# A change to a kernel

A Trainium2 kernel in raw Bass. Each change is traced through the code before it is run; then its result is given, and at the end why.

## The inputs

From the reference program:

~~~python
D_MODEL = 1024
BATCH = 1
SEQ = 512
DEPTH = 2
CHUNK = 64
N_A_LAYERS = DEPTH // 2
N_B_LAYERS = DEPTH - N_A_LAYERS
A_HEADS = 8
A_KEY_DIM = 128
A_VAL_DIM = D_MODEL // A_HEADS
A_FORGET_DIM = A_HEADS * A_KEY_DIM
A_IN_DIM = 2 * A_FORGET_DIM + 2 * D_MODEL
B_HEADS = 16
B_HEAD_DIM = D_MODEL // B_HEADS
B_DIM = B_HEADS * B_HEAD_DIM
B_PAST_CHUNKS = 8
B_BAND = (B_PAST_CHUNKS + 1) * CHUNK
REL_CLIP = 256
N_REL = REL_CLIP + CHUNK
FFN_DIM = -(-8 * D_MODEL // (3 * 256)) * 256
NORM_EPS = 1e-6
N_MOD = 6
MASK_VALUE = -1e30
MIN_FORGET = 1e-30
DEPTH_2 = 1
D_INNER = D_MODEL
M_WIDTH = D_INNER // 2
M_HEADS = 4
M_HEAD_DIM = M_WIDTH // M_HEADS
H_WIDTH = D_INNER - M_WIDTH
H_GROUPS = 8
HYENA_ORDER = 2
N_DIR = 2
CHUNK_2 = 128
FILTER_EMB = 33
FILTER_HIDDEN = 64
N_SIN = 3
DECAY_TARGET = 1e-2
FAST_DECAY_PCT = 0.3
SLOW_DECAY_PCT = 1.5
D_FF = 4 * D_MODEL
N_GATE = 2 * N_DIR * M_HEADS
EPS = 1e-6
OFF_MQ = 0
OFF_MK = OFF_MQ + M_WIDTH
OFF_HV = OFF_MK + M_WIDTH
def setup_inputs(seed=0):
    out = dict(first_inputs(seed))
    for name, value in second_inputs(seed + 1).items():
        if name != "x":
            out[name + "_2"] = value
    return out
def setup_inputs(seed=0):
    import zlib
    import numpy as np
    out = dict(_drawn_inputs(seed))
    spreads = {}
    factors = {'norm_mix': 6.774,
     'norm_ffn': 4.657,
     'a_out_norm': 7.838,
     'kv_norm': 8.0,
     'b_rel_bias': 2.927}
    for name, (base, spread) in spreads.items():
        noise = np.random.default_rng([zlib.crc32(name.encode()), seed]).standard_normal(out[name].shape)
        drawn = base * np.exp(spread * noise) if base else spread * noise
        out[name] = __import__('jax').numpy.asarray(drawn.astype(out[name].dtype))
    for name, factor in factors.items():
        out[name] = (out[name] * factor).astype(out[name].dtype)
    return out
~~~

## The kernel

This version passes the check below. Parts that the changes do not touch are left out, as marked.

~~~python
import math
from contextlib import ExitStack
import concourse.bass as bass
from concourse import mybir
F32 = mybir.dt.float32
F32R = mybir.dt.float32r
I8 = mybir.dt.int8
ALU = mybir.AluOpType
ACT = mybir.ActivationFunctionType
AX = mybir.AxisListType
P = 128
SEQ = 512
D = 1024
KC = D // P
TB = SEQ // P
SLOT = 2048
A_HEADS = 8
B_HEADS = 16
HD = D // B_HEADS
REL_CLIP = 256
CHUNK = 64
FFN = 2816
M_HEADS = 4
HW = 512
D_FF = 4 * D
FH = 64
FE = 33
NLEV = 7
EPS = 1e-6
MIN_FORGET = 1e-30
MASK_VALUE = -1e30
TWO_PI = 2 * math.pi
TWO_PI_HI = 6.28125
ROUND = 1.5 * 2.0**23
VEC_ORDER = [("c", 8), ("mod_b0", 48), ("kv_mod_b", 16), ("mod_b1", 48), ("norm_mix0", 8), ("norm_mix1", 8),
             ("norm_ffn0", 8), ("norm_ffn1", 8), ("kv_norm", 8), ("final_norm", 8), ("pre2", 8), ("post2", 8),
             ("mlp_pre2", 8), ("mlp_post2", 8), ("a_lb", 8), ("a_out_norm", 1), ("conv_w", 60), ("conv_b", 20),
             ("mlstm_norm", 4), ("hyena_norm", 4), ("filt_b", 3), ("filt_fr", 3), ("b_gates", 1)]
VEC = {}
_at = 0
for _n, _w in VEC_ORDER:
    VEC[_n] = (_at, _at + _w)
    _at += _w
NVEC = _at
FFN_CH = FFN // P
MLP_CH = D_FF // P
FFN_G = FFN_CH // 2
# ... lines 48 to 54 stand in the diff
    def w(label, n, mods=0):
        for i in range(n):
            s.append(("W", label, i))
            s.extend([("M",)] * mods)
    def one(label, i, mods=0):
        s.append(("W", label, i))
        s.extend([("M",)] * mods)
    s.extend([("M",)] * M_DIRECT)
    for i in range(4):
        one("spec", i)
    for idx, (label, i) in enumerate(A_SLOTS):
        one(label, i, 1 if 1 <= idx <= M_HOOKED else 0)
    w("wo0", 4)
# ... lines 68 to 74 stand in the diff
            if g < FFN_G:
                put("fi", 2 * g)
                put("fi", 2 * g + 1)
            if g:
                put("fo", g - 1)
    ffn("0")
    w("kk", 4, 1)
    for x in ("vv", "qq", "wo1"):
        w(x, 4)
    ffn("1")
    w("mgate", 1)
    w("mqk", 4)
    w("mv", 2)
    w("mo", 2)
    w("h2", 6)
    w("dft", 8)
    w("wo2", 4)
    for g in range(MLP_G + 1):
        if g < MLP_G:
            one("mi", g)
        if g:
            one("mout", g - 1)
    return s
A_SLOTS = [("p0", 0), ("p0", 1), ("v0", 0), ("v0", 1), ("p0", 2), ("g0", 0), ("p0", 3), ("p0", 4), ("v0", 2), ("v0", 3),
           ("p0", 5), ("p0", 6), ("g0", 1), ("p0", 7), ("g0", 2), ("g0", 3)]
HOOKS = 8
PAIR_STEPS = 10
HEAD_START = [16, 35, 46, 58, 70, 90, 101, 114, 125]
def plan_heads():
    at = {}
    for h in range(A_HEADS):
        first, gap = HEAD_START[h], HEAD_START[h + 1] - HEAD_START[h]
        for i in range(PAIR_STEPS + 1):
            at.setdefault(first + i * gap // (PAIR_STEPS + 1), []).append(("pair", h, i) if i < PAIR_STEPS else ("out", h, 0))
        out = first + PAIR_STEPS * gap // (PAIR_STEPS + 1)
        for later, kind in ((2, "columns"), (3, "diagonal"), (4, "spread"), (6, "result")):
            at.setdefault(out + later, []).append((kind, h, 0))
    return at
A_EVENTS = plan_heads()
A_PLACES = HOOKS * len(A_SLOTS)
A_LATE = [e for x in sorted(A_EVENTS) if x >= A_PLACES for e in A_EVENTS[x]]
def events_at(idx, hook):
    return A_EVENTS.get(idx * HOOKS + hook, [])
STREAM = plan_stream()
W_AT, W_LIST, M_BEFORE = {}, [], []
for _s in STREAM:
    if _s[0] == "W":
        W_AT[_s[1:]] = len(W_LIST)
        W_LIST.append(_s[1:])
    else:
        M_BEFORE.append(len(W_LIST))
W_STREAM = [s for s, item in enumerate(STREAM) if item[0] == "W"]
M_STREAM = [s for s, item in enumerate(STREAM) if item[0] == "M"]
NW = len(W_LIST)
NM = len(M_BEFORE)
NVMOD = NM // 4
# ... lines 131 to 138 stand in the diff
    count = {"act": 0, "dve": 0}
    events = [0]
    def out(label, n, who, share=1, slots=()):
        first.setdefault(label, len(ready))
        for i in range(n):
            if i % share == 0:
                count[who] += 1
            frees.append((who, count[who]))
            events[0] += 1
            ready.append(events[0])
            if slots and (i + 1) % (n // len(slots)) == 0:
                used[W_AT[slots[(i + 1) // (n // len(slots)) - 1]]] = events[0]
    def part(slot):
        events[0] += 1
        used[W_AT[slot]] = events[0]
    out("filt", 3, "dve")
    for o in (0, 1):
        out(f"taps{o}", 2 * TB, "dve")
        out(f"spec{o}", 4, "act", slots=[("spec", 2 * o)])
        out(f"spec{o}", 5, "act", slots=[("spec", 2 * o + 1)])
    for label, i in A_SLOTS:
        if label == "p0":
            out(f"zf{i}", 1, "act")
            out(f"q{i}", 1, "act", slots=[(label, i)])
        elif label == "g0":
            out(f"g{i}", 2, "act", slots=[(label, i)])
        elif i % 2 == 0:
            part((label, i))
        else:
            out(f"v{i // 2}", 4, "act", slots=[(label, i)])
    out("wo0", 8, "dve", slots=[("wo0", i) for i in range(4)])
    def ffn(layer):
        for g in range(FFN_G + 1):
            if g < FFN_G:
                for i in (2 * g, 2 * g + 1):
                    out(f"fi{layer}_{i}", 2, "dve", 2, [(f"fi{layer}", i)])
            if g:
                out(f"fo{layer}_{g - 1}", 8, "dve", 1, [(f"fo{layer}", g - 1)])
    ffn("0")
    out("kk", 8, "act", slots=[("kk", i) for i in range(4)])
    for i in (0, 1):
        part(("vv", 2 * i))
        out(f"vv{i}", 4, "act", slots=[("vv", 2 * i + 1)])
    out("qq", 8, "act", slots=[("qq", i) for i in range(4)])
    out("wo1", 8, "dve", slots=[("wo1", i) for i in range(4)])
    ffn("1")
    out("mgate", 1, "act", slots=[("mgate", 0)])
    out("mqk", 8, "dve", slots=[("mqk", i) for i in range(4)])
    part(("mv", 0))
    out("mv", 4, "act", slots=[("mv", 1)])
    out("mo", 4, "act", slots=[("mo", 0), ("mo", 1)])
    out("h2", 12, "dve", slots=[("h2", i) for i in range(6)])
    for o in (0, 1):
        for f in range(4):
            out(f"fa{o}_{f}", 1, "act", slots=[("dft", 4 * o)] if f == 3 else ())
            out(f"fb{o}_{f}", 1, "dve", slots=[("dft", 4 * o + 1)] if f == 3 else ())
        part(("dft", 4 * o + 2))
        out(f"iy{o}", 4, "dve", slots=[("dft", 4 * o + 3)])
    out("wo2", 8, "dve", slots=[("wo2", i) for i in range(4)])
    for g in range(MLP_G + 1):
        if g < MLP_G:
            out(f"mi{g}", 2, "dve", 1, [("mi", g)])
        if g:
            out(f"mout{g - 1}", 8, "dve", 1, [("mout", g - 1)])
    return first, ready, frees, used
FIRST, READY, FREES, USED = plan_outputs()
GRAM_PER_HEAD = 11
def gram_free(j):
    h, i = divmod(j, GRAM_PER_HEAD)
    return ("dve", NLEV * h + i + 1) if i < NLEV else ("act", (GRAM_PER_HEAD - NLEV) * h + i - NLEV + 1)
NORM = {"mix0": 0, "ffn0": 9, "kv": 10, "ffn1": 11, "final": 12, "pre2": 13, "post2": 14, "mlp_pre2": 15, "mlp_post2": 16}
MAIN = {"mix0": 0, "ffn0": 1, "kv": 2, "ffn1": 3, "final": 4, "pre2": 5, "post2": 6, "mlp_pre2": 7, "mlp_post2": 8}
U_SPEC, U_MIX0, U_YA, U_FFN0, U_KV, U_MIX1, U_O, U_FFN1, U_PRE2 = 0, 8, 16, 24, 32, 40, 48, 56, 64
U_Y = [72, 80]
U_MIX2, U_MLP = 88, 96
G_SPEC, G_FFN0, G_FFN1 = 0, 8, 8 + FFN_CH
G_Z = [8 + 2 * FFN_CH, 12 + 2 * FFN_CH]
G_MLP = 16 + 2 * FFN_CH
NG = 4
MRING = 6
FROM_NORM = {"mix0": 0, "ffn0": 8, "kv": 16, "mix1": 24, "ffn1": 32, "pre2": 40, "mlp_pre2": 48}
def build(nc, A, stop=None):
    hi_ring, raw_ring = 2, 3
    ctx = ExitStack()
    with ctx:
# ... lines 224 to 237 left out
        modc = sb("modc", [P, NVMOD * KC])
# ... lines 239 to 256 left out
        class Arena:
            def __init__(self, at=0):
                self.at = at
            def __call__(self, words):
                a = self.at
                self.at += words
                assert self.at <= pool_words, self.at
# ... lines 264 to 355 left out
        u_t, u_h, u_l = sem("u_t"), sem("u_h"), sem("u_l")
# ... lines 357 to 365 left out
        cv_y, cv_q, tr_done, tr_ev = (sem(x) for x in ("cv_y", "cv_q", "tr_done", "tr_ev"))
        ml_sum = sem("ml_sum")
        mg_q, mg_e, mg_l, mg_rows, mg_tr, mg_cc, mg_em = (
            sem(x) for x in ("mg_q", "mg_e", "mg_l", "mg_rows", "mg_tr", "mg_cc", "mg_em"))
        ml_mb, ml_a, ml_w, ml_m, ml_s, ml_p, ml_num, ml_nev, ml_den, ml_rd, ml_bc, ml_h, ml_sq, ml_bf = (
            sem(x) for x in ("ml_mb", "ml_a", "ml_w", "ml_m", "ml_s", "ml_p", "ml_num", "ml_nev", "ml_den", "ml_rd",
                             "ml_bc", "ml_h", "ml_sq", "ml_bf"))
        ml_col, ml_root, ml_diag, ml_nbc, ml_y = (sem(x) for x in ("ml_col", "ml_root", "ml_diag", "ml_nbc", "ml_y"))
        sp_in = [sem("sp_in0"), sem("sp_in1")]
        hy_y, hy_sq, hy_rs, hy_rt, hy_n, hy_tr, hy_yf = (
            sem(x) for x in ("hy_y", "hy_sq", "hy_rs", "hy_rt", "hy_n", "hy_tr", "hy_yf"))
        out_done = sem("out_done")
        block = ctx.enter_context(nc.Block())
        def vcol(name, i=0):
            return vec[:, VEC[name][0] + i:VEC[name][0] + i + 1]
        def vcols(name):
            return vec[:, VEC[name][0]:VEC[name][1]]
        def mcol(v, c):
            return modc[:, v * KC + c:v * KC + c + 1]
        def summed(m):
            return (m_hooked, M_STEPPED.index(m) + 1) if m < M_POOLED else (m_pooled, m - M_POOLED + 1)
        def free_of(n):
            who, value = FREES[n]
            return free[who], value
        def used(label, i):
            return USED[W_AT[(label, i)]]
        def released(n):
            names = {v: k for k, v in NORM.items()}
            if n not in names:
                return a_yd, n
            name = names[n]
            if name in ("final", "post2"):
                return h_upd, 8 if name == "final" else 16
            return u_t, FROM_NORM["mix1" if name == "kv" else name] + 8
        def finished(name, c):
            first = {"ffn0": "wo0", "kv": f"fo0_{FFN_G - 1}", "ffn1": "wo1", "final": f"fo1_{FFN_G - 1}", "post2": "wo2",
                     "mlp_post2": f"mout{MLP_G - 1}"}
            if name == "mix0":
                return x_in, 16
            if name in ("pre2", "mlp_pre2"):
                return h_upd, (0 if name == "pre2" else 8) + c + 1
            return free_of(FIRST[first[name]] + c)
        def left_half(ap, m):
            return ap.rearrange("p (n two m) -> p n two m", two=2, m=m)[:, :, 0, :]
        def right_half(ap, m):
            return ap.rearrange("p (n two m) -> p n two m", two=2, m=m)[:, :, 1, :]
        @block.sync
        def _(sp):
            sp.dma_start(vec[:, :], A["vec"]).then_inc(vec_in, 16)
            sp.dma_start(f_w1[0:FE, :], A["filt_w1"]).then_inc(filt_in, 16)
            sp.dma_start(f_z[0:FE, :], A["filt_z"]).then_inc(filt_in, 16)
            sp.dma_start(f_w2[0:FH, :, :], A["filt_w23"]).then_inc(filt_in, 16)
            where = []
            w = m = 0
            for s, item in enumerate(STREAM):
                if s >= raw_ring:
                    kind, n = where[s - raw_ring]
                    if kind == "W":
                        sp.wait_ge(lo_done, n + 1)
                    elif n < M_DIRECT and n not in M_STEPPED:
                        sp.wait_ge(mod_sum, n + 1)
                    else:
                        sp.wait_ge(*summed(n))
                if item[0] == "W":
                    src = A["wts"][W_SOURCE[w]]
                    where.append(("W", w))
                    w += 1
                else:
                    src = A["wts"][M_SOURCE + m]
                    where.append(("M", m))
                    m += 1
                sp.dma_start(raw[s % raw_ring][:, :], src).then_inc(raw_in[s % raw_ring], 16)
            sp.wait_ge(h_upd, 24)
            sp.dma_start(A["out"].rearrange("(c p) t -> p c t", p=P), H[:, :, :]).then_inc(out_done, 16)
            sp.wait_ge(out_done, 16)
        @block.gpsimd
        def _(pl):
            links = [0]
            def link(ins):
                ins.then_inc(plink, 1)
# ... lines 446 to 452 stand in the diff
                    pl.wait_ge(raw_in[s % raw_ring], 16 * (s // raw_ring + 1))
                    chunks = src[:, :].rearrange("p (k c) -> p k c", k=KC)
                    link(pl.tensor_tensor(chunks, chunks, cact[:, :].unsqueeze(2).broadcast_to((P, KC, 256)), ALU.mult))
                    link(pl.tensor_tensor(src[:, 0:1024], src[:, 0:1024], src[:, 1024:2048], ALU.add))
                    link(pl.tensor_tensor(src[:, 0:512], src[:, 0:512], src[:, 512:1024], ALU.add))
                    if m >= MRING:
                        pl.wait_ge(mod_sum, m - MRING + 1)
                    pl.tensor_tensor(macc[:, m % MRING, :], src[:, 0:256], src[:, 256:512], ALU.add).then_inc(m_pooled, 1)
            pl.memset(zcol[:, 0:1], 0.0).then_inc(const_ready, 1)
            pl.memset(zcol[:, 1:2], EPS).then_inc(const_ready, 1)
            pl.memset(onec[:, :], 1.0).then_inc(const_ready, 1)
            pl.memset(ones[:, :], 1.0).then_inc(const_ready, 1)
            pl.dma_start(f_w4[0:FH, :], A["filt_w4"]).then_inc(taps_in, 16)
            pl.dma_start(win, A["window"]).then_inc(taps_in, 16)
            pl.dma_start(f_bias[0:1, :], A["filt_bias"]).then_inc(taps_in, 16)
            pl.dma_start(ident[:, :], A["ident"]).then_inc(taps_in, 16)
            pl.dma_start(masks, A["masks"]).then_inc(mask_in, 16)
            pl.wait_ge(mask_in, 16)
            pl.tensor_copy(a_mask, masks.rearrange("p (l t) -> p l t", l=NLEV)).then_inc(mask_ready, 1)
            sum_mods()
            pl.wait_ge(*finished("kv", KC - 1))
            for h in range(B_HEADS + 1):
                if h < B_HEADS:
                    if h >= 2:
                        pl.wait_ge(at_sc, 4 * (h - 1))
                    pl.dma_start(b_T[:, h % 2, :], A["rel"][h]).then_inc(rel_in[h % 2], 16)
                if h:
                    g = h - 1
                    pl.wait_ge(rel_in[g % 2], 16 * (g // 2 + 1))
                    pl.memset(b_T[0:CHUNK, g % 2, SEQ - CHUNK:SEQ], MASK_VALUE).then_inc(rel_ready, 1)
            pl.wait_ge(*finished("final", KC - 1))
            pl.dma_start(m_tri, A["tri"]).then_inc(m_in, 16)
            pl.dma_start(m_sel[0:M_HEADS, :, :], A["sel"]).then_inc(m_in, 16)
            pl.wait_ge(m_in, 32)
            def mask_of(h):
                for d in range(2):
                    pl.wait_ge(ml_w, 2 * h + d + 1)
                    for i in range(TB):
                        c = m_off[d][i] + (0 if d == 0 else i * P)
                        w = m_w[:, 2 * (h % 2) + d, c:c + P]
                        last = pl.tensor_tensor(w, w, m_tri[:, d, :], ALU.mult)
                    last.then_inc(ml_m, 1)
            mask_of(0)
            for h in range(M_HEADS):
                pl.wait_ge(ml_p, 8 * (h + 1))
                if h:
                    pl.wait_ge(ml_den, h)
                for d in range(2):
                    blocks = [m_w[:, 2 * (h % 2) + d, m_off[d][i]:] for i in range(TB)]
                    total = m_sum[:, d, :]
                    if d == 0:
                        pl.tensor_copy(total[:, 0:P], blocks[0][:, 0:P])
                        link(pl.tensor_tensor(total[:, P:SEQ], blocks[0][:, P:SEQ], blocks[1][:, 0:SEQ - P], ALU.add))
                        link(pl.tensor_tensor(total[:, 2 * P:SEQ], total[:, 2 * P:SEQ], blocks[2][:, 0:2 * P], ALU.add))
                        ins = pl.tensor_tensor(total[:, 3 * P:SEQ], total[:, 3 * P:SEQ], blocks[3][:, 0:P], ALU.add)
                    else:
                        pl.tensor_copy(total[:, 3 * P:SEQ], blocks[3][:, 3 * P:SEQ])
                        link(pl.tensor_tensor(total[:, 0:3 * P], blocks[3][:, 0:3 * P], blocks[2][:, 0:3 * P], ALU.add))
                        link(pl.tensor_tensor(total[:, 0:2 * P], total[:, 0:2 * P], blocks[1][:, 0:2 * P], ALU.add))
                        ins = pl.tensor_tensor(total[:, 0:P], total[:, 0:P], blocks[0][:, 0:P], ALU.add)
                    ins.then_inc(ml_sum, 1)
                if h + 1 < M_HEADS:
                    mask_of(h + 1)
            pl.wait_ge(ml_y, M_HEADS)
            for o in (0, 1):
                for f in range(4):
                    if 4 * o + f >= 2:
                        pl.wait_ge(hy_y, 4 * o + f - 1)
                    pl.dma_start(h_kA[:, f % 2, :], spec_dram[o, 0, f]).then_inc(sp_in[f % 2], 16)
                    pl.dma_start(h_kB[:, f % 2, :], spec_dram[o, 1, f]).then_inc(sp_in[f % 2], 16)
        @block.tensor
        def _(pe):
            events = [0]
            def three(out, lh, ll, rh, rl, start, stop):
                pe.matmul(out, lh, rh, start=start, stop=False, skip_group_check=True)
                pe.matmul(out, lh, rl, start=False, stop=False, skip_group_check=True)
                return pe.matmul(out, ll, rh, start=False, stop=stop, skip_group_check=True)
            def complete(mm, n=None, slot=None):
                mm.then_inc(product, 1)
                events[0] += 1
                assert n is None or READY[n] == events[0], (n, READY[n], events[0])
                assert slot is None or USED[slot] == events[0], (slot, USED[slot], events[0])
# ... lines 535 to 538 left out
            def weights(label, i):
                w = W_AT[(label, i)]
                pe.wait_ge(lo_done, w + 1)
                return w, w_hi[w % hi_ring], w_lo[w % hi_ring]
            def mods(w):
                for m in range(M_DIRECT, NM):
                    if M_BEFORE[m] == w:
                        for sums, vectors in MOD_POINTS:
# ... lines 547 to 566 left out
            def wait_u(count):
                pe.wait_ge(u_l, count)
# ... lines 569 to 655 left out
            for o in (0, 1):
# ... lines 657 to 671 left out
                slot_four("spec", 2 * o, first, *sums,
                          (lambda k: (g_l, k + 1)) if o == 0 else (lambda k: (u_l, 4 + k + 1)))
# ... lines 674 to 677 left out
                for j in range(5):
                    b = claim(first + 4 + j)
                    sh, sl = difs if j else sums
                    for k in range(4):
                        pe.wait_ge(*((u_l, k + 1) if o == 0 else (g_l, 4 + k + 1)))
# ... lines 683 to 762 left out
            def ffn(layer, ucount, gcount):
                for g in range(FFN_G + 1):
                    if g < FFN_G:
                        for i in (2 * g, 2 * g + 1):
                            slot_std(f"fi{layer}", i, FIRST[f"fi{layer}_{i}"], ucount)
                    if g:
                        slot_out(f"fo{layer}", g - 1, FIRST[f"fo{layer}_{g - 1}"], gcount)
            norm("ffn0")
            ffn("0", U_FFN0, G_FFN0)
            norm("kv")
            for i in range(4):
                slot_std("kk", i, FIRST["kk"] + 2 * i, U_KV)
            for i in range(4):
                slot_tok("vv", i, FIRST[f"vv{i // 2}"], U_KV)
# ... lines 777 to 798 left out
            def weighted(h):
                pe.wait_ge(at_pt, 4 * (h + 1))
                r = (h % 2) * HD
                if h % 2 == 0 and h >= 4:
                    pe.wait_ge(u_l, U_O + h // 2 - 1)
# ... lines 804 to 807 left out
            pe.wait_ge(mod_col, NVMOD)
# ... lines 809 to 910 left out
            for o in (0, 1):
# ... lines 912 to 921 left out
                slot_four("dft", 4 * o + 2, FIRST[f"iy{o}"], u_hi[:, 0:4, :], u_lo[:, 0:4, :],
                          lambda k, o=o: (u_l, U_Y[o] + 2 * k + 1), stop=False)
                slot_four("dft", 4 * o + 3, FIRST[f"iy{o}"], u_hi[:, 4:8, :], u_lo[:, 4:8, :],
                          lambda k, o=o: (u_l, U_Y[o] + 2 * k + 2), start=False)
# ... lines 926 to 943 left out
        def _(act):
# ... lines 945 to 954 left out
            def ahead(label, i):
                feed(W_AT[(label, i)] + hi_ring - 1)
# ... lines 957 to 1101 left out
            def ffn(layer, ucount, gcount, sg):
                ahead_done = 0
                for g in range(FFN_G + 1):
                    if g < FFN_G:
                        for i in (2 * g, 2 * g + 1):
                            n = FIRST[f"fi{layer}_{i}"]
                            ahead(f"fi{layer}", i)
                            if i >= 2:
                                act.wait_ge(*free_of(FIRST[f"fi{layer}_{i - 2}"] + 1))
                            act.activation(ff_s[:, i % 2, :], read(n)[:, :], ACT.Silu).then_inc(sg_done, 1)
                            act.wait_ge(*free_of(n + 1))
                            if g >= 2:
                                act.wait_ge(product, used(f"fo{layer}", g - 2))
                            act.activation(g_hi[:, (gcount + i) % NG, :], ff_h[:, i % 2, :], ACT.Copy).then_inc(g_h, 1)
                    if g:
                        ahead(f"fo{layer}", g - 1)
            root(NORM["ffn0"])
            modulated("ffn0", U_FFN0, SC2_0, SH2_0, lambda c: used("wo0", 3))
            ffn("0", U_FFN0, G_FFN0, 0)
            squares("kv", H)
            root(NORM["kv"])
            modulated("kv", U_KV, KSC, KSH, lambda c: used("fi0", FFN_CH - 1))
# ... lines 1124 to 1273 left out
            for c in range(4):
                act.wait_ge(hy_tr, c + 1)
                act.wait_ge(u_l, U_MIX2 + 4 + max(c - 1, 0))
# ... lines 1277 to 1308 left out
        def _(dve):
# ... lines 1310 to 1315 left out
            def take_mods(point):
                sums, vectors = MOD_POINTS[point]
                dve.wait_ge(mod_sum, sums)
                for e in range(MOD_POINTS[point - 1][1] if point else 0, vectors):
# ... lines 1320 to 1335 left out
            def ahead(label, i):
                feed(W_AT[(label, i)] + hi_ring - 1)
# ... lines 1338 to 1340 left out
            def lower_u(n, k, src):
                dve.wait_ge(u_h, n + 1)
                dve.tensor_tensor(u_lo[:, k, :], src, u_hi[:, k, :].bitcast(F32), ALU.subtract).then_inc(u_l, 1)
# ... lines 1344 to 1368 left out
            def normalised(name, n, count, gain, shift=None):
# ... lines 1370 to 1372 left out
                def lower(c):
# ... lines 1374 to 1379 left out
                    ins.then_inc(u_l, 1)
                for c in range(KC):
                    if c >= 4:
                        dve.wait_ge(u_l, count + c - 3)
# ... lines 1384 to 1397 left out
            def sum_mod(m, k):
                s = M_STREAM[m]
                src, acc = raw[s % raw_ring], macc[:, m % MRING, :]
                if k == 0:
                    dve.wait_ge(cact_ready, 1)
                    dve.wait_ge(raw_in[s % raw_ring], 16 * (s // raw_ring + 1))
                    if m >= MRING:
                        dve.wait_ge(mod_sum, m - MRING + 1)
                    dve.tensor_scalar(acc, src[:, 0:256], cact[:, 0:1], None, ALU.mult).then_inc(m_step, 1)
                else:
                    dve.wait_ge(m_step, (KC - 1) * M_STEPPED.index(m) + k)
                    ins = dve.scalar_tensor_tensor(acc, src[:, k * 256:(k + 1) * 256], cact[:, k:k + 1], acc, ALU.mult, ALU.add)
                    ins.then_inc(m_hooked if k == KC - 1 else m_step, 1)
# ... lines 1411 to 1419 left out
            for i in range(3):
# ... lines 1421 to 1429 left out
                for x in range(KC):
                    sum_mod(2 * i + 1, x)
            for x in range(KC):
                sum_mod(7, x)
# ... lines 1434 to 1466 left out
            modulated("mix0", 0, U_MIX0, SC1_0, SH1_0)
            dve.wait_ge(spec_out[0], 16 * 8)
            dve.wait_ge(spec_out[1], 16 * 8)
            dve.wait_ge(mask_ready, 1)
            link(dve.memset(a_p, 0.0))
            def head_keys(h):
                lb, oml, noml = (lbt[:, x, h:h + 1] for x in (4, 5, 6))
                f, k = a_tot[:, h % 2, :], a_k[:, h % 2, :]
                dve.wait_ge(*free_of(FIRST[f"zf{h}"]))
                link(dve.tensor_scalar(f, zf, oml, lb, ALU.mult, ALU.add))
                dve.tensor_scalar(f, f, MIN_FORGET, None, ALU.max)
                if h >= 2:
                    dve.wait_ge(gram_ready, GRAM_PER_HEAD * (h - 2) + 10)
                dve.tensor_scalar(k, zf, 1.0, noml, ALU.subtract, ALU.mult).then_inc(a_keys, 1)
            def level(h, step):
                f, k, q = a_tot[:, h % 2, :], a_k[:, h % 2, :], a_q[:, h % 2, :]
                j = GRAM_PER_HEAD * h + step
                dve.wait_ge(gram_ready, j + 1)
                if step == 0:
                    dve.wait_ge(a_keys, h + 1)
                    dve.tensor_tensor(q, q, f, ALU.mult).then_inc(a_qf, 1)
                    dve.wait_ge(a_qf, h + 1)
                else:
                    m = 1 << (step - 1)
                    n = SEQ // m
                    tot = f if m == 1 else ssum[:, SEQ - 2 * n:SEQ - n]
                    even, odd = (tot.rearrange("p (n two) -> p n two", two=2)[:, :, x] for x in (0, 1))
                    if step > 1:
                        dve.wait_ge(a_lvl, 8 * h + step - 1)
                    if m < 128:
                        dve.tensor_tensor(ssum[:, SEQ - n:SEQ - n // 2], even, odd, ALU.mult)
                    spread = (P, n // 2, m)
                    dve.tensor_tensor(right_half(q, m), right_half(q, m), even.unsqueeze(2).broadcast_to(spread), ALU.mult)
                    dve.tensor_tensor(left_half(k, m), left_half(k, m), odd.unsqueeze(2).broadcast_to(spread), ALU.mult).then_inc(a_lvl, 1)
                if step < NLEV:
                    b = bank[4 + j % 2]
                    if step:
                        dve.wait_ge(gfree["dve"], NLEV * h + step)
                    dve.copy_predicated(a_p[:, h % 2, :, :], a_mask[:, step, :].unsqueeze(1).broadcast_to((P, TB, P)),
                                        b[:, :].rearrange("p (t s) -> p t s", t=TB)).then_inc(gfree["dve"], 1)
            def do(events):
                for kind, h, step in events:
                    if kind == "pair" and step <= NLEV + 1:
                        level(h, step)
                    elif kind == "diagonal":
                        factors(1 + h)
                    elif kind == "result":
                        dve.wait_ge(a_os, h + 1)
                        dve.wait_ge(n_bc, 1 + h + 1)
                        dve.scalar_tensor_tensor(a_y[:, h, :], bank[6][:, :], vcol("a_out_norm"), uf[h % 2], ALU.mult, ALU.mult).then_inc(a_yd, 1)
            def gated(h):
                dve.wait_ge(a_yd, h + 1)
                dve.wait_ge(*free_of(FIRST[f"g{h // 2}"] + h % 2))
                dve.tensor_tensor(a_y[:, h, :], a_y[:, h, :], a_gate[:, h % 4, :], ALU.mult).then_inc(a_gated, 1)
            results = gates = gated_heads = 0
            for idx, (label, i) in enumerate(A_SLOTS):
                for k in range(HOOKS):
                    do(events_at(idx, k))
                    results += sum(kind == "result" for kind, _, _ in events_at(idx, k))
                    if gated_heads < min(results, gates):
                        gated(gated_heads)
                        gated_heads += 1
                    if k == 2:
                        ahead(label, i)
                    if idx < M_HOOKED:
                        sum_mod(M_DIRECT + idx, k)
                if label == "p0":
                    head_keys(i)
                if label == "g0":
                    gates = 2 * i + 2
            do(A_LATE)
            for h in range(gated_heads, A_HEADS):
                gated(h)
            take_mods(MODS_FFN0)
            for h in range(A_HEADS):
                lower_u(U_YA + h, h, a_y[:, h, :])
            for i in range(4):
                ahead("wo0", i)
                for c in (2 * i, 2 * i + 1):
                    residual("wo0", c, G1_0, (x_in, 16))
# ... lines 1547 to 1552 stand in the diff
                for g in range(FFN_G + 1):
                    if g < FFN_G:
                        for i in (2 * g, 2 * g + 1):
                            n = FIRST[f"fi{layer}_{i}"]
                            ahead(f"fi{layer}", i)
# ... lines 1558 to 1563 stand in the diff
                        if g == 1 and layer == "0":
                            take_mods(MODS_OUT0)
                        for c in range(KC):
                            before = FIRST[mixer] if g == 1 else FIRST[f"fo{layer}_{g - 2}"]
# ... lines 1568 to 1573 stand in the diff
            factors(NORM["ffn0"])
            modulated("ffn0", NORM["ffn0"], U_FFN0, SC2_0, SH2_0)
            ffn("0", G_FFN0, 0, G2_0, "wo0", "kv")
            add_square("kv", KC - 1)
            factors(NORM["kv"])
            take_mods(MODS_KV)
            modulated("kv", NORM["kv"], U_KV, KSC, KSH)
            for label in ("kk", "vv"):
                for i in range(4):
                    ahead(label, i)
            take_mods(MODS_ALL)
            modulated("mix1", NORM["kv"], U_MIX1, SC1_1, SH1_1)
            for i in range(4):
                ahead("qq", i)
            def scores(h):
                def maximum(j):
                    x = 4 * (h % 2) + j
                    dve.wait_ge(at_sc, 4 * h + j + 1)
                    dve.tensor_reduce(b_mx[:, x:x + 1], b_s[h % 2][:, b_off[j]:b_off[j] + (j + 1) * P], AX.X, ALU.max,
                                      negate=True).then_inc(at_mx, 1)
                dve.wait_ge(rel_ready, h + 1)
                for j in range(TB):
                    n = (j + 1) * P
                    dve.wait_ge(at_s, 4 * h + j + 1)
                    if h >= 2:
                        dve.wait_ge(at_tr, 4 * (h - 2) + j + 1)
                    y = SEQ - P - j * P
                    dve.scalar_tensor_tensor(b_s[h % 2][:, b_off[j]:b_off[j] + n], bank[j][:, 0:n], HD ** -0.5,
                                             b_T[:, h % 2, y:y + n], ALU.mult, ALU.add).then_inc(at_sc, 1)
                    if j:
                        maximum(j - 1)
                maximum(TB - 1)
            scores(0)
            scores(1)
            def inverse_sums(h):
                x = 4 * (h % 2)
                dve.wait_ge(at_e, 4 * (h + 1))
                link(dve.reciprocal(b_rc[:, x:x + 4], b_sm[:, x:x + 4]))
                on_diagonal(b_dg[:, h % 2, :, :], b_rc[:, x:x + 4]).then_inc(at_p, 1)
            inverse_sums(0)
            for h in range(B_HEADS):
                if h + 1 < B_HEADS:
                    inverse_sums(h + 1)
                if h + 2 < B_HEADS:
                    scores(h + 2)
                if h and h % 2 == 0:
                    lower_u(U_O + h // 2 - 1, h // 2 - 1, bank[6 + (h // 2 - 1) % 2][:, :])
            lower_u(U_O + 7, 7, bank[7][:, :])
            for i in range(4):
                ahead("wo1", i)
                for c in (2 * i, 2 * i + 1):
                    residual("wo1", c, G1_1, free_of(FIRST[f"fo0_{FFN_G - 1}"] + c))
                    if c:
                        add_square("ffn1", c - 1)
            add_square("ffn1", KC - 1)
            factors(NORM["ffn1"])
            modulated("ffn1", NORM["ffn1"], U_FFN1, SC2_1, SH2_1)
            ffn("1", G_FFN1, FFN_CH, G2_1, "wo1", "final")
            add_square("final", KC - 1)
            factors(NORM["final"])
            dve.wait_ge(n_bc, NORM["final"] + 1)
            for c in range(KC):
                dve.scalar_tensor_tensor(H[:, c, :], bank[6][:, :], vcol("final_norm", c), H[:, c, :], ALU.mult, ALU.mult).then_inc(h_upd, 1)
                if c:
                    add_square("pre2", c - 1)
            dve.wait_ge(h_upd, KC)
            add_square("pre2", KC - 1)
            factors(NORM["pre2"])
            normalised("pre2", NORM["pre2"], U_PRE2, lambda c: vcol("pre2", c))
            def outer_taps(n, c, count):
                y, b = cv[:, count % 2, :], read(n)
                w = VEC["conv_w"][0]
                dve.wait_ge(cv_y, count + 1)
                link(dve.scalar_tensor_tensor(y[:, 1:SEQ], b[:, 0:SEQ - 1], vec[:, w + c:w + c + 1], y[:, 1:SEQ], ALU.mult, ALU.add))
                dve.scalar_tensor_tensor(y[:, 0:SEQ - 1], b[:, 1:SEQ], vec[:, w + 40 + c:w + 40 + c + 1], y[:, 0:SEQ - 1],
                                         ALU.mult, ALU.add).then_inc(free["dve"], 1)
            ahead("mgate", 0)
            dve.wait_ge(*free_of(FIRST["mgate"]))
            for d in range(2):
                dve.tensor_copy(gi[0:M_HEADS, d, :], g_all[64 * d:64 * d + M_HEADS, :])
# ... lines 1654 to 1732 left out
            for o in (0, 1):
# ... lines 1734 to 1739 left out
                for f in range(4):
# ... lines 1741 to 1743 left out
                    if f >= 2:
                        dve.wait_ge(u_l, U_Y[o] + 2 * (f - 1))
# ... lines 1746 to 1850 left out
def pack(inputs):
# ... lines 1852 to 1857 left out
    def put(name, value):
        a, z = VEC[name]
        assert value.shape[1] == z - a, name
# ... lines 1861 to 1902 left out
    def slot(label, i):
# ... lines 1904 to 1909 left out
        if label[:2] in ("fi", "fo"):
# ... lines 1911 to 1925 left out
    wts = np.empty((M_SOURCE + NM, P, SLOT), np.float32)
# ... lines 1927 to 1974 left out
~~~

## The check

Each version is built for the chip and then run in the instruction-level simulator with its race detector on. The run must end, and the outputs must be finite and agree with the reference within bounds. A version can fail by a data race, a semaphore race, a deadlock, NaN or inf, wrong values, a read of memory that it has not written, or a refusal by the build. The simulator fills memory that was never written with NaN and refuses most reads of bytes that still belong to an earlier tile.

## Change 1, to the kernel above

~~~diff
--- before.py
+++ after.py
@@ -48,7 +48,7 @@
 MLP_G = MLP_CH // 2
 M_DIRECT = 8
 M_HOOKED = 12
-M_POOLED = M_DIRECT + M_HOOKED
+M_POOLED = M_DIRECT + M_HOOKED + 32
 M_STEPPED = [1, 3, 5, 7, *range(M_DIRECT, M_POOLED)]
 def plan_stream():
     s = []
@@ -68,7 +68,7 @@
     left = [32]
     def ffn(layer):
         def put(label, i):
-            m = min(left[0], 2 if label == "fi" and i == 1 else 1) if layer == "0" else 0
+            m = min(left[0], {("fi", 0): 0, ("fi", 2): 2}.get((label, i), 1)) if layer == "0" else 0
             left[0] -= m
             one(label + layer, i, m)
         for g in range(FFN_G + 1):
@@ -131,8 +131,8 @@
 (SH1_0, SC1_0, G1_0, SH2_0, SC2_0, G2_0, KSH, KSC, SH1_1, SC1_1, G1_1, SH2_1, SC2_1, G2_1) = range(14)
 SCALES = {SC1_0: (0, "norm_mix0"), SC2_0: (1, "norm_ffn0"), KSC: (2, "kv_norm"), SC1_1: (3, "norm_mix1"), SC2_1: (4, "norm_ffn1")}
 MODS_MIX0, MODS_FFN0, MODS_OUT0, MODS_KV, MODS_ALL = range(5)
-MOD_POINTS = [(M_DIRECT, 2), (M_POOLED, 5), (24, 6), (52, 13), (NM, NVMOD)]
-assert sum(b <= W_AT[("fo0", 0)] - 1 for b in M_BEFORE) == 24
+MOD_POINTS = [(M_DIRECT, 2), (M_DIRECT + M_HOOKED, 5), (24, 6), (52, 13), (NM, NVMOD)]
+assert sum(b <= W_AT[("fo0", 0)] for b in M_BEFORE) == 24
 assert sum(b <= W_AT[("kk", 0)] for b in M_BEFORE) == 52
 def plan_outputs():
     first, ready, frees, used = {}, [], [], {}
@@ -446,7 +446,7 @@
                 links[0] += 1
                 pl.wait_ge(plink, links[0])
             def sum_mods():
-                pl.wait_ge(u_l, U_FFN0 + KC)
+                pl.wait_ge(u_l, U_KV + KC)
                 for m in range(M_POOLED, NM):
                     s = M_STREAM[m]
                     src = raw[s % raw_ring]
@@ -1547,6 +1547,9 @@
                     if c:
                         add_square("ffn0", c - 1)
             def ffn(layer, gcount, sg, gate, mixer, after):
+                def placed(label, i):
+                    w = W_AT[(label + layer, i)]
+                    return [(m, k) for m in range(M_DIRECT + M_HOOKED, M_POOLED) if M_BEFORE[m] == w + 1 for k in range(KC)]
                 def lag(i):
                     if i >= 0:
                         lower_g(gcount + i, ff_h[:, i % 2, :])
@@ -1558,6 +1561,8 @@
                             lag(i - 1)
                             dve.wait_ge(sg_done, sg + i + 1)
                             dve.tensor_tensor(ff_h[:, i % 2, :], ff_s[:, i % 2, :], read(n + 1)[:, :], ALU.mult).then_inc(free["dve"], 1)
+                            for m, k in placed("fi", i):
+                                sum_mod(m, k)
                     else:
                         lag(FFN_CH - 1)
                     if g:
@@ -1568,6 +1573,8 @@
                             residual(f"fo{layer}_{g - 1}", c, gate, free_of(before + c))
                             if c == 1:
                                 ahead(f"fo{layer}", g - 1)
+                            for m, k in placed("fo", g - 1)[c::KC]:
+                                sum_mod(m, k)
                             if g == FFN_G and c:
                                 add_square(after, c - 1)
             add_square("ffn0", KC - 1)
~~~

### Trace

1. Hunks in order.
   - `M_POOLED` goes from 20 to 52, so `M_STEPPED` becomes `[1,3,5,7,8..51]`. `summed(m)` uses both.
   - `put` gives `fi` 0 no mod, `fi` 2 two, every other layer-0 FFN slot one, capped by `left`.
   - `MOD_POINTS[1]` keeps 20 under a new spelling. The `fo0` assertion moves from `W_AT - 1` to `W_AT`.
   - Pool's `sum_mods` waits for `U_KV + KC` = 40 instead of 32.
   - DVE `ffn` gains `placed`, and `sum_mod` calls after each product and inside the residual loop. These touch `raw`, `macc`, `m_step`, `m_hooked`.

2. Counts. `FFN_CH` = 22, `FFN_G` = 11, so there are 33 FFN slots. The mods are 8 direct, 12 hooked, 32 in the FFN and 4 after `kk`: NM = 56, NVMOD = 14. The FFN order gives m=20 after fi1; 21, 22 after fi2; 23 after fi3; 24 after fo0; 25, 26 after fi4, fi5; 27 after fo1; and finally 49, 50 after fi20, fi21 and 51 after fo9. `left` is then 0, so fo10 gets none. For `sum(b <= W_AT[("fo0", 0)] ...) == 24`: m=23 has `M_BEFORE` = W_AT(fi3)+1 = W_AT(fo0) and is counted; m=24 is one higher and is not. The count is 24. For `kk`, m=51 is counted and m=52 (W_AT(kk0)+1) is not: 52. Both assertions hold.

3. Does `placed` run each mod exactly once and in order? It selects m in 20..51 with `M_BEFORE[m] == w + 1`, which is the mods directly behind that slot. A `fi` slot runs its list whole: fi2 gives m=21 k=0..7, then m=22. An `fo` slot has one mod, hence eight pairs, and `[c::KC]` at c yields only k=c. Eight residual trips therefore give k=0..7 in order. Layer "1" finds no m in the range. So DVE follows 1,3,5,7,8,..,51, the order of `M_STEPPED`.

4. Semaphore values. For m=20 the index is 16: k=0 brings `m_step` from 112 to 113, and k=1 waits 7·16+1 = 113. k=7 waits 119, which k=6 supplies, and raises `m_hooked` to 17 = `index + 1`. For m=51 the index is 47: k=1 waits 330, k=7 waits 336, and `m_hooked` becomes 48. Each step waits for the previous step's completion, so the accumulation in `acc` does not rest on DVE's drain, which the Trainium skill says does not protect a read after a write on that engine.

5. Could the raw ring of 3 now deadlock? The stream is wo0_3, fi0, fi1, M20, fi2, M21, M22, fi3, M23, fo0, M24, fi4, M25, fi5, M26, fo1, M27, fi6. Each load waits for the item three places earlier.
   - i=1: DVE `ahead` feeds fi2, whose load needs fi0 lowered. M20 needs wo0_3 lowered. After the product M20 is summed.
   - i=2: `ahead` feeds fi3. Earlier in SP's queue come M21 (needs fi1) and M22 (needs M20 summed, done at i=1); fi3 itself needs fi2. Then M21 and M22 are summed.
   - i=3: `ahead` feeds fo0, which needs M22; M23 needs M21. Both were summed at i=2. M23 is then summed.
   - fo0: at c=0 M24 is required; its load needs fi3 lowered. At c=1 `ahead` feeds fi4, which needs M23. Both are met.
   - i=4: `ahead` feeds fi5, which needs M24, finished at c=7. M25 needs fo0.
   - i=5 and fo1: fo1 needs M25, M26 needs fi4, M27 needs fi5, fi6 needs M26. The three-slot pattern then repeats to m=51.
   No load waits on a sum that DVE reaches only after needing that load.

6. Does ACT's feed close a cycle? ACT at i=2 feeds fi3, which needs M20. DVE sums M20 after the product of i=1; that product needs `sg_done`, which ACT raised at i=1. ACT at i=4 feeds fi5, which needs M24, finished in fo0's residual loop. That loop needs fi4's high half for `ahead` at c=1, and ACT supplied it in its own `ahead("fo0", 0)` before i=4. fo0's matmuls need g chunks 0 and 1: `lag(0)` ran at i=1 and `lag(1)` at i=2. No cycle.

7. `macc` reuse: `dve.wait_ge(mod_sum, m - MRING + 1)` asks 15 for m=20 and 46 for m=51. PE's column sums trail by about one slot, while six ring places span about six mods, so the value has arrived or will arrive from earlier PE slots. Pool's m=52 waits 47, covering m=46, the last user of place 4. PE's read of m=46 follows `m_hooked`, so the write is ordered across DVE, PE and Pool, provided that PE waits on `summed(m)` in the unprinted body of `mods`.

8. Suspicion: `take_mods(MODS_OUT0)` waits `mod_sum` ≥ 24 before any fo0 residual, and m=23 now has `M_BEFORE` = W_AT(fo0), where formerly the 24th had W_AT(fi3). DVE has summed M23 before the wait, and fo0 was fed at i=3. If PE calls `mods(w)` at the head of slot fo0, the 24th increment comes without residuals. If it called it after fo0's eight outputs, bank claims could wait on residuals behind this very wait. The body of `slot_out` and the bank ring are left out. The printed signature takes the slot's own w, and the `kk` assertion admits `b <= W_AT[("kk", 0)]` for a point that must be taken before `kk` gets its input; that fits a call at the head. Nothing printed makes a deadlock.

9. For m=24, now in slot fi4, PE may wait for the point-24 columns to be taken; DVE took them before fo0's residuals. The sum of M24 finishes at c=7, which needs only fo0's outputs, complete before slot fi4. For m=51 the slot is fo10, ahead of `take_mods(MODS_KV)`, which follows the FFN. How these waits are keyed inside `mods` is not printed; `MOD_POINTS` itself keeps its numbers.

10. Pool tail: it waits for `u_l` 40. kk2's load needs M52 summed. DVE raises `u_l` to 40 in `modulated("kv", ...)` before `ahead("kk", 1)` feeds kk2; only kk0 had to be fed before, by `ahead("fo0", 10)`. ACT writes its kv units before its `kk` feeds as well. `rel` loads only start later, and DVE needs them after `qq`. `summed(52)` = (`m_pooled`, 1), matching four Pool increments.

11. Raw reuse by DMA: SP waits `summed(n)`, so after k=7, which follows the completion of k=0..6; no read of `src` is left open. The operands of `sum_mod` are SBUF tiles already used by the same instruction for m=8..19, so legality does not change. No buffer grows.

12. Weighing: ring order, counts and semaphore values close. The riskiest access is M23's place against `take_mods(MODS_OUT0)`: DVE sums M23 before the wait, and the assertion at `W_AT[("fo0", 0)]` fits `mods(w)` at the slot's head, though that call is unprinted. The remaining risk is a hang there. The forecast is a pass.

Verdict before the run: it passes the check (chance of passing: 82 in 100).

### Result

The version deadlocked.

~~~text
DeadlockException: Deadlock detected!
simulate(): machine quiescent with 6 timeline(s) still parked — deadlock:
  Core 0: PE waits for DVE, DVE waits for PE.
  Core 0: PE is stuck at I-3253 (EventSemaphore, just before kernel.py:527): out_free_dve (Sem113) is 31 and must be >= 32. DVE I-16355 (TensorScalarPtr, kernel.py:1397) would add 1, but comes 2 instructions after I-16351, where DVE is stuck; 427 more instructions would add to it.
  Core 0: DVE is stuck at I-16351 (TensorTensor, kernel.py:1321): mod_sum (Sem108) is 23 and must be >= 24. PE I-3290 (Matmult, kernel.py:553) would add 1, but comes 29 instructions after I-3253, where PE is stuck; 32 more instructions would add to it.
  Core 0: PL is stuck at I-512 (EventSemaphore, just before kernel.py:455): u_l (Sem141) is 32 and must be >= 40. DVE I-17322 (TensorScalarPtr, kernel.py:1379) would add 1, but comes 547 instructions after I-16351, where DVE is stuck; 71 more instructions would add to it.
  Core 0: ACT is stuck at I-13266 (EventSemaphore, just before kernel.py:953): raw_in2 (Sem102) is 288 and must be >= 304. SP I-166 (DMACopy, kernel.py:437) would add 16, but SP is stuck at it; 54 more instructions would add to it.
  Core 0: SP is stuck at I-166 (DMACopy, kernel.py:437): m_hooked (Sem105) is 20 and must be >= 21. DVE I-16396 (TensorScalarPtr, kernel.py:1409) would add 1, but comes 26 instructions after I-16351, where DVE is stuck; 27 more instructions would add to it.
~~~

## Trying a fix

PE waits for `out_free_dve` 32 and has it at 31: 3 `filt`, 16 `taps`, 8 `wo0`, 4 layer-0 `fi` products. The 32nd is the first `fo0` residual. DVE stands before it in `take_mods(MODS_OUT0)`, at `mod_sum` 23 of 24. The 24th sum is m=23, which `put` now places behind `fi` 3, so `M_BEFORE` is `W_AT[("fo0", 0)]`. PE likely makes it behind claims of slot `fo0`. The `fi` 0 entry of 0 pushed it there, and the assertion was relaxed to match. `G2_0` ends at vector 6, hence 24 mods, so the wait must stay. A repair in `put` needs four mods behind `fi` 0 to 2, at most two per slot, because DVE feeds the next slot before summing them. Giving `fi` 0 one mod suffices, with the old assertion restored.

~~~diff
--- before.py
+++ after.py
@@ -69,5 +69,5 @@
     def ffn(layer):
         def put(label, i):
-            m = min(left[0], {("fi", 0): 0, ("fi", 2): 2}.get((label, i), 1)) if layer == "0" else 0
+            m = min(left[0], 2 if label == "fi" and i == 2 else 1) if layer == "0" else 0
             left[0] -= m
             one(label + layer, i, m)
@@ -133,5 +133,5 @@
 MODS_MIX0, MODS_FFN0, MODS_OUT0, MODS_KV, MODS_ALL = range(5)
 MOD_POINTS = [(M_DIRECT, 2), (M_DIRECT + M_HOOKED, 5), (24, 6), (52, 13), (NM, NVMOD)]
-assert sum(b <= W_AT[("fo0", 0)] for b in M_BEFORE) == 24
+assert sum(b <= W_AT[("fo0", 0)] - 1 for b in M_BEFORE) == 24
 assert sum(b <= W_AT[("kk", 0)] for b in M_BEFORE) == 52
 def plan_outputs():
~~~

The layer-0 slots now hold m=20, m=21, then 22 and 23 behind `fi` 2, so m=23 belongs to slot `fi` 3 and needs no residual. Both assertions count 24 and 52. Loading `fi` 3 needs only `fi` 2 lowered, and loading `fi` 2 needs m=20, summed after the first product. The last mod, m=51, moves to `fi` 21. The risk is an unprinted PE wait or a later race that the hang hid; a pass is likely. Chance of passing: 88 in 100.

The patched version passed the check.

The run confirms that the four mods behind `fi` 0 to 2 cure the hang; the version was not run on a chip. It gives up only the empty place behind `fi` 0. "Loading `fi` 3 needs only `fi` 2 lowered" is false: SP first queues m=23, whose load needs m=21 summed, which DVE does after the product of `fi` 1. The place of PE's call was a marked guess, since those lines are left out; the message bears it out, because PE stands at the wait that only the first `fo0` residual meets, 29 instructions before the matmul that would raise `mod_sum` to 24. The restored assertion guards the placement and was not tested alone.

## Why change 1 failed

The rule is an order between engines: `take_mods(MODS_OUT0)` stands before every `fo0` residual, so PE has to reach the 24th sum without one. Before the change the bound `W_AT[("fo0", 0)] - 1` kept that mod in slot `fi` 3 or earlier.

A chip would hang too: the code makes the two waits circular, and the Trainium skill's page on debugging hangs lists unsatisfiable semaphore waits as a cause.

The trace in hindsight. Step 8 went wrong. It found the right wait, the right mod and the exact danger, then settled it by assuming that `mods(w)` stands at the head of slot fo0.

Its support was the signature `mods(w)`, which does not say where in the slot the call stands, and the assertion `b <= W_AT[("kk", 0)]`, which proves nothing. m=51 has `M_BEFORE` = W_AT(fo10) and m=52 has W_AT(kk0)+1, so the count is 52 with or without `- 1`. Besides, `take_mods(MODS_KV)` comes after the residuals, so no residual waits on it in that way.

The printed evidence pointed the other way. The passing kernel asserted `b <= W_AT[("fo0", 0)] - 1`, with the 24th mod at W_AT(fi3), and the change loosened exactly that bound by one slot. Since DVE takes point 24 before it frees any fo0 output, the old bound is best read as keeping that mod in a slot before fo0, as the patched version does again.

The remark in step 12 that the loosened assertion "fits" repeats the error. The counts in steps 2 to 4 hold.

To carry over. When a change moves work in a plan and loosens an assertion on its place, read the old bound as an ordering between engines: check that the consumer's wait does not stand before the releases that the producer needs to reach that work.
